# A change to a kernel

A Trainium2 kernel in Tile. Each change is traced through the code before it is run; then its result is given, and at the end why.

## The inputs

From the reference program:

~~~python
D_MODEL = 1024
BATCH = 1
SEQ = 256
DEPTH = 2
N_HEADS = 16
HEAD_DIM = D_MODEL // N_HEADS
D_FF = ((8 * D_MODEL // 3 + 127) // 128) * 128
CONV_WIDTH = 3
CHUNK = 64
Q_BLOCK = 128
N_A_LAYERS = DEPTH // 2
N_B_LAYERS = DEPTH - N_A_LAYERS
RMS_EPS = 1e-6
FORGET_BIAS = 3.0
N_MIXERS = 2
N_ATTN_LAYERS = (DEPTH + 1) // 2
N_REC_LAYERS = DEPTH // 2
HEAD_DIM_2 = 64
N_HEADS_2 = D_MODEL // HEAD_DIM_2
N_KV_HEADS = 2
GROUP = N_HEADS_2 // N_KV_HEADS
ATTN_WIDTH = N_HEADS_2 * HEAD_DIM_2
KV_WIDTH = N_KV_HEADS * HEAD_DIM_2
ATTN_IN = 2 * ATTN_WIDTH + 2 * KV_WIDTH
WINDOW = 128
ATTN_BLOCK = 128
ROPE_THETA = 500000.0
ROPE_DIM = HEAD_DIM_2 // 4
REC_HEADS = 8
REC_KEY_DIM = 128
REC_VALUE_DIM = D_MODEL // REC_HEADS
FORGET_DIM = REC_HEADS * REC_KEY_DIM
REC_WIDTH = REC_HEADS * REC_VALUE_DIM
REC_IN = 2 * FORGET_DIM + 2 * REC_WIDTH
REC_CHUNK = 32
NORM_EPS = 1e-6
_drawn_inputs = setup_inputs
def setup_inputs(seed=0):
    out = dict(first_inputs(seed))
    for name, value in second_inputs(seed + 1).items():
        if name != "x":
            out[name + "_2"] = value
    return out
def setup_inputs(seed=0):
    import zlib
    import numpy as np
    out = dict(_drawn_inputs(seed))
    spreads = {}
    factors = {'pre_norm_w_2': 3.141,
     'post_norm_w_2': 4.831,
     'attn_sinks_2': 5.254,
     'rec_lb_logits_2': 2.802,
     'rec_gnorm_w_2': 27.207,
     'attn_b_out_2': 8.0}
    for name, (base, spread) in spreads.items():
        noise = np.random.default_rng([zlib.crc32(name.encode()), seed]).standard_normal(out[name].shape)
        drawn = base * np.exp(spread * noise) if base else spread * noise
        out[name] = __import__('jax').numpy.asarray(drawn.astype(out[name].dtype))
    for name, factor in factors.items():
        out[name] = (out[name] * factor).astype(out[name].dtype)
    return out
~~~

## The kernel

This version passes the check below. Parts that the changes do not touch are left out, as marked.

~~~python
from contextlib import ExitStack
import numpy as np
import concourse.bass as bass
import concourse.tile as tile
from concourse import mybir
from concourse._compat import with_exitstack
F32 = mybir.dt.float32
F32R = mybir.dt.float32r
BF16 = mybir.dt.bfloat16
U8 = mybir.dt.uint8
I32 = mybir.dt.int32
AF = mybir.ActivationFunctionType
ALU = mybir.AluOpType
AX = mybir.AxisListType
P = 128
T = 256
D = 1024
KC = D // P
H = 16
DH = 64
DFF = 2816
NFF = DFF // P
EPS = 1e-6
NEG = -1.0e30
PCOLS = {}
_off = 0
for _n, _w in (
    ("sb_pre", 8), ("sb_post", 8), ("kv_g", 8), ("fox_pre", 8), ("fox_post", 8),
    ("ffn_pre0", 8), ("ffn_pre1", 8), ("ffn_post0", 8), ("ffn_post1", 8),
    ("pre2_0", 8), ("pre2_1", 8), ("post2_0", 8), ("post2_1", 8), ("b_out", 8),
    ("lg0", 8), ("lg1", 8), ("bq", 8), ("bz", 8), ("bk", 1), ("bv", 1),
    ("gn", 1), ("sinks", 16), ("b_f", 1),
    ("cw0", 4 * 2 * NFF), ("cw1", 4 * 2 * NFF),
):
    PCOLS[_n] = (_off, _w)
    _off += _w
NPAR = _off
LEVELS = (1, 2, 4, 8, 16, 32, 64)
FULL = 3
@with_exitstack
def tile_model(
    ctx: ExitStack, tc, x_t, par, pos, cf, cb, cm,
    w_qkv, w_o, w_kv, w_f, w_fq, w_fo, w_up, w_dn, w_ain, w_aout, w_rin, w_rout,
    out, dbg=None,
):
    nc = tc.nc
    V, S, G, PE = nc.vector, nc.scalar, nc.gpsimd, nc.tensor
    const = ctx.enter_context(tc.tile_pool(name="const", bufs=1))
    wraw = ctx.enter_context(tc.tile_pool(name="wraw", bufs=3))
    wspl = ctx.enter_context(tc.tile_pool(name="wspl", bufs=7))
    big = ctx.enter_context(tc.tile_pool(name="big", bufs=2))
    tmp = ctx.enter_context(tc.tile_pool(name="tmp", bufs=2))
    psum = ctx.enter_context(tc.tile_pool(name="psum", bufs=6, space=bass.MemoryType.PSUM))
    def bank(shape=(P, 2, T)):
        return psum.tile(list(shape), F32, tag="b", name="bank")
    def act_set(dt, name):
        return big.tile([P, KC, T], dt, tag="set", name=name, bufs=6)
    def t2(name, shape=(P, 2, T), dt=F32):
        return tmp.tile(list(shape), dt, tag="t2", name=name, bufs=16)
    hx = big.tile([P, KC, T], F32, tag="h", name="hx", bufs=2)
    pt = const.tile([P, NPAR], F32, name="pt")
    cft = const.tile([P, 4 * P + 2], F32, name="cft")
    cbt = const.tile([P, 9 * P + H], BF16, name="cbt")
    cmt = const.tile([P, FULL + 2, P], U8, name="cmt")
    rc, rs, rcq, rsq = [const.tile([P, T], F32, name=n) for n in ("rc", "rs", "rcq", "rsq")]
    wfh = const.tile([P, KC, H], F32R, name="wfh")
    wfl = const.tile([P, KC, H], F32R, name="wfl")
    mhalf = const.tile([P, 1], F32, name="mhalf")
    warm = const.tile([P, T], BF16, name="warm")
    negtri_r = const.tile([P, P], F32R, name="negtri_r")
    NP0 = 160
    def first_loads():
        nc.scalar.dma_start(pt[:, 0:NP0], par[:, 0:NP0])
        raws = feed.start()
        for q in range(4):
            nc.sync.dma_start(hx[:, 2 * q:2 * q + 2], x_t[:, 2 * q:2 * q + 2])
            for i in range(2):
                c = slice(q * 512, q * 512 + 512)
                (nc.scalar if q == 0 and i == 0 else nc.sync).dma_start(raws[i][:, c], srcs[i][:, c])
        V.memset(mhalf, -0.5)
        V.memset(warm, 1.0)
    def more_loads():
        nc.sync.dma_start(cft, cf)
        feed.load()
        nc.sync.dma_start(pt[:, NP0:], par[:, NP0:])
        stage = act_set(F32, "stage").rearrange("p c t -> p (c t)")
        nc.sync.dma_start(stage[:, 0:9 * P + H], cb)
        stage2 = act_set(F32, "stage2").rearrange("p c t -> p (c t)")
        nm = (FULL + 2) * P
        nc.sync.dma_start(stage2[:, 0:nm], cm)
        wf = stage2[:, nm:nm + P]
        nc.sync.dma_start(wf, w_f)
        nc.sync.dma_start(rcq.bitcast(I32), pos)
        def casts():
            V.tensor_copy(cbt, stage[:, 0:9 * P + H])
            V.tensor_copy(negtri_r, negtri)
        def later():
            V.tensor_copy(cmt.rearrange("p a b -> p (a b)"), stage2[:, 0:nm])
            split2(wf.rearrange("p (k c) -> p k c", k=KC), wfh, wfl)
        return casts, later
    ident = cft[:, 0:P]
    ones_d = cft[:, P:2 * P]
    negtri = cft[:, 2 * P:3 * P]
    negone = cft[:, 3 * P:4 * P]
    invf = cft[:, 4 * P:4 * P + 1]
    rsgn = cft[:, 4 * P + 1:4 * P + 2]
    identb = cbt[:, 0:P]
    m_strict = cbt[:, P:2 * P]
    m_causal = cbt[:, 2 * P:3 * P]
    m_gqa = cbt[:, 3 * P:6 * P]
    m_fox = cbt[:, 6 * P:9 * P]
    sel = cbt[:, 9 * P:9 * P + H]
    def pc(name, i=0, n=1):
        o, w = PCOLS[name]
        return pt[:, o + i:o + i + n]
    NH = 7
    NR = 3
    POOL_EVERY = 2
    srcs = []
    for g in range(4):
        srcs += [w_qkv[3 * g + i] for i in range(3)]
    srcs += [w_o[i] for i in range(4)]
    def ffn_srcs(layer):
        r, d = [], 0
        for j in range(NFF):
            r.append(w_up[layer, j])
            if j >= 5 and j % 2 == 1:
                r.append(w_dn[layer, d])
                d += 1
        r += [w_dn[layer, i] for i in range(d, NFF // 2)]
        return r
    srcs += ffn_srcs(0)
    for g in range(4):
        srcs += {0: [w_kv[i] for i in range(4)] + [w_fq[0]], 1: [w_fq[1]]}.get(g, [w_kv[2 * g], w_fq[g], w_kv[2 * g + 1]])
    srcs += [w_fo[i] for i in range(4)]
    srcs += ffn_srcs(1)
    srcs += [w_ain[i] for i in (0, 1, 5, 2, 6, 3, 7, 4, 8)]
    srcs += [w_aout[i] for i in range(4)]
    RIN = ("F0", "U0", "V0", "F1", "U1", "Z0", "V1", "F2", "U2", "Z1", "F3", "U3", "V2", "Z2", "V3", "Z3")
    srcs += [w_rin[4 * int(n[1]) + "FUVZ".index(n[0])] for n in RIN]
    srcs += [w_rout[i] for i in range(4)]
    NG = len(srcs)
    class Feed:
        def __init__(self):
            self.raw, self.hi, self.lo = {}, {}, {}
            self.loaded = 0
            self.pieces = 0
            self.split = 0
            self.pool = 0
            self.taken = 0
            self.done = set()
            self.late = None
        def load(self):
            while self.loaded < NG and self.loaded < self.split // 2 + NR and self.late is None:
                i = self.loaded
                self.raw[i] = wraw.tile([P, 2048], F32, tag="raw", name="raw")
                nc.sync.dma_start(self.raw[i], srcs[i])
                self.loaded += 1
        def start(self):
            for i in range(2):
                self.raw[i] = wraw.tile([P, 2048], F32, tag="raw", name="raw")
            self.loaded, self.pieces = 2, 4
            for p in range(4):
                self.hi[p] = wspl.tile([P, 1024], F32R, tag="whi", name="whi")
                self.lo[p] = wspl.tile([P, 1024], F32R, tag="wlo", name="wlo")
            return [self.raw[i] for i in range(2)]
        def quarter(self, q):
            for i in range(2):
                p, c = 2 * i + q // 2, slice(q % 2 * 512, q % 2 * 512 + 512)
                raw = self.raw[i][:, q * 512:q * 512 + 512]
                S.copy(self.hi[p][:, c], raw)
                V.tensor_tensor(self.lo[p][:, c], raw, self.hi[p][:, c].bitcast(F32), op=ALU.subtract)
            self.split = q + 1
        def flush(self):
            if self.late is not None:
                p, raw = self.late
                V.tensor_tensor(self.lo[p], raw, self.hi[p].bitcast(F32), op=ALU.subtract)
                self.late = None
        def pump(self, n=1):
            for _ in range(n):
# ... lines 181 to 186 left out
                self.hi[p] = wspl.tile([P, 1024], F32R, tag="whi", name="whi")
                self.lo[p] = wspl.tile([P, 1024], F32R, tag="wlo", name="wlo")
                raw = self.raw[i][:, half * 1024:half * 1024 + 1024]
                S.copy(self.hi[p], raw)
                if self.pool > 0 and p % POOL_EVERY == POOL_EVERY - 1:
                    G.tensor_tensor(self.lo[p], raw, self.hi[p].bitcast(F32), op=ALU.subtract)
                else:
                    self.late = (p, raw)
                self.pieces += 1
                self.split = self.pieces
        def need(self, p):
            while self.pieces <= p:
                q = self.pieces
                self.pump()
                assert self.pieces > q
            if self.late is not None and self.late[0] == p:
                self.flush()
    feed = Feed()
    class Gran:
        def __init__(self, k):
            self.i = feed.taken
            self.k = k // 2
            feed.taken += 1
            self.t = {}
        def get(self, k):
            half, kk = divmod(k, self.k)
            p = 2 * self.i + half
            if p not in self.t:
                feed.need(p)
                self.t[p] = [x[p].rearrange("p (k c) -> p k c", k=self.k) for x in (feed.hi, feed.lo)]
            return [x[:, kk] for x in self.t[p]]
        def end(self, half):
            feed.done.add(2 * self.i + half)
    class Lazy:
        def __init__(self, f):
            self.f, self.v = f, None
        def __call__(self):
            if self.v is None:
                self.v = self.f()
            return self.v
    def mm3(o, wh, wl, ah, al, first, last, tok=False, part=None):
        ps = [(wh, ah), (wl, ah), (wh, al)]
        for i in {None: (0, 1, 2), 0: (0, 1), 1: (2,)}[part]:
            w, x_ = ps[i][::-1] if tok else ps[i]
            PE.matmul(o, w, x_, start=(first and i == 0), stop=(last and i == 2), skip_group_check=True)
    def cols_unit(gr, bk, a, j, k, tok, part=None):
        def f():
# ... lines 234 to 244 left out
    def cols(a, tok=False, then=None):
        gr, bk = Gran(KC), Lazy(bank)
        us = [cols_unit(gr, bk, a, j, k, tok) for k in range(KC) for j in range(2)]
        if then is not None:
            us.append(lambda: then(bk()))
        return us
    def cols_outer(a, toks):
        gs = [(Gran(KC), Lazy(bank)) for _ in toks]
        per = [[cols_unit(gr, bk, a, j, k, tok, part) for part in range(2)
                for (gr, bk), tok in zip(gs, toks) for j in range(2)] for k in range(KC)]
        return per, [bk for _, bk in gs]
    def rows_unit(gr, acc, kk, c, act, first, last):
        def f():
            wh, wl = gr.get(kk)
            ah, al = act
            cs = slice(c * P, (c + 1) * P)
            mm3(acc()[c // 2][:, c % 2], wh[:, cs], wl[:, cs], ah, al, first and c % 2 == 0, last)
            if c == KC - 1:
                gr.end(kk)
        return f
    def rows(acc, acts, first=False):
        gr = Gran(2)
        return [rows_unit(gr, acc, kk, c, acts[kk], first and kk == 0, False)
                for kk in range(2) for c in range(KC)]
    def rows_last(acc, acts):
        gr = Gran(2)
        return [[rows_unit(gr, acc, kk, c, acts[kk], False, kk == 1) for kk in range(2)]
                for c in range(KC)]
# ... lines 273 to 281 left out
    cnt = [0]
    def run(units, slots=(), pool=0):
        n, m, done = len(units), len(slots), 0
        for i, u in enumerate(units):
            while done < m and done * n <= i * m:
                for f in slots[done]:
                    f()
                done += 1
            u()
            cnt[0] += 1
            feed.pool = pool - i
            if cnt[0] % 4 == 0:
                feed.pump()
        feed.pool = 0
        for sl in slots[done:]:
            for f in sl:
                f()
    def pipeline(items, stride, offs, start=lambda i: 0):
        m = len(items) - 1
        slots = [[] for _ in range(start(m) + m * stride + offs[max(len(st) for st in items) - 1] + 1)]
        for i, st in enumerate(items):
            for s, f in enumerate(st):
                slots[start(i) + i * stride + offs[s]].append(f)
        return slots
    def place(slots, n, unit, stages, step=1):
        at = -(-(unit + 1) * len(slots) // n)
        for i, f in enumerate(stages):
            slots[at + i * step].append(f)
    LOGEXP = "natural_log_exp_and_others"
    WARM = (11, 14)
    def keep_warm(n):
        b = bank((P, T))
        for _ in range(n):
            PE.matmul(b, warm[:, 0:P], warm, start=True, stop=True, skip_group_check=True)
    class SumSq:
        def __init__(self):
            self.run, self.tail, self.b = None, [], None
        def add(self, src, bias=0.0, tail=False):
            sq = tmp.tile([P, T], F32, tag="sq", name="sq", bufs=5)
# ... lines 321 to 325 left out
            else:
                nr = tmp.tile([P, T], F32, tag="sqr", name="sqr", bufs=2)
                G.tensor_tensor(nr, self.run, sq, op=ALU.add)
                self.run = nr
        def join(self):
            x, y = self.tail
            V.tensor_tensor(x, x, y, op=ALU.add)
            self.tail = [x]
        def cols(self, last):
            first = self.b is None
            xs = [self.run] if first else []
            if first:
                self.b = bank((P, 2, P))
            if last:
                xs += self.tail
            for i, x_ in enumerate(xs):
                for t in range(2):
                    PE.matmul(self.b[:, t], x_[:, t * P:(t + 1) * P], ones_d, start=(first and i == 0 and t == 0),
                              stop=(last and i == len(xs) - 1), skip_group_check=True)
    def rms_of(b, n, scale=1.0):
        r = tmp.tile([P, n], F32, tag="rcol", name="rcol", bufs=4)
        V.tensor_scalar(r, b[:, :, 0], scale, EPS, op0=ALU.mult, op1=ALU.add)
        G.tensor_tensor(r, r, mhalf.to_broadcast([P, n]), op=ALU.pow)
        return r
    def rms_rows(r):
        n = r.shape[1]
        b = bank((P, n * P))
        for i in range(n):
            PE.matmul(b[:, i * P:(i + 1) * P], r[:, i:i + 1].to_broadcast([P, P]), ident, start=(i == 0), stop=True, skip_group_check=True)
        return b
    def enter(chunk, gains, toks, table=None, before=None):
        sets = [(act_set(F32R, "ah"), act_set(F32R, "al")) for _ in gains]
        per, bks = cols_outer(sets[0], toks)
        ssq = SumSq()
        hs = []
        def split_hi(s, c):
            S.activation(sets[s][0][:, c], hs[c], AF.Copy, scale=pc(gains[s], c))
        def split_lo(s, c):
            ah, al = sets[s]
            V.scalar_tensor_tensor(al[:, c], hs[c], pc(gains[s], c), ah[:, c].bitcast(F32),
                                   op0=ALU.mult, op1=ALU.subtract)
        def products(c):
            for u in per[c]:
                u()
                cnt[0] += 1
        for c in range(KC + 1):
            if c < KC:
                if before is not None and c % 2 == 0:
                    before(c // 2)
                hs.append(chunk(c))
                split_hi(0, c)
            if c > 0:
                split_lo(0, c - 1)
                ssq.add(hs[c - 1])
                products(c - 1)
        rstd = tmp.tile([P, T], F32, tag="rstd", name="rstd", bufs=2)
        rcol = Lazy(lambda: rms_of(ssq.b, 2))
        box = {}
        def inv():
            rcol()
            if table is not None:
                S.preload_act_table_set(table)
        def rows_mm():
            box[0] = rms_rows(rcol())
        sl = [[], [lambda: ssq.cols(True)], [inv], [], [rows_mm], [lambda: V.tensor_copy(rstd, box[0])]]
        for s in range(1, len(gains)):
            sl += [[lambda c=c: split_hi(s, c), lambda c=c: split_lo(s, c)] for c in range(KC)]
        return sets, rstd, rcol, [b() for b in bks], sl
    def leave(h, acc, last_units, g, bias=None, last=False):
        ssq = SumSq()
        hn = big.tile([P, KC, T], F32, tag="h", name="hn", bufs=2)
        for i, c in enumerate((0, 2, 4, 6, 1, 3, 5, 7)):
            for u in last_units[c]:
                u()
            y = acc()[c // 2][:, c % 2]
            ssq.add(y, 0.0 if bias is None else pc(bias, c), i > 4)
            if bias is None:
                V.tensor_scalar(hn[:, c], y, pc(g, c), None, op0=ALU.mult)
            else:
                V.tensor_scalar(hn[:, c], y, pc(bias, c), pc(g, c), op0=ALU.add, op1=ALU.mult)
            if i == KC - 2:
                ssq.join()
        ssq.cols(False)
        keep_warm(2)
        ssq.cols(True)
        r = rms_of(ssq.b, 2)
        feed.pump(2)
        keep_warm(WARM[0])
        rb = rms_rows(r)
        if last:
            rs_ = tmp.tile([P, T], F32, tag="rstd", name="rb", bufs=2)
            S.copy(rs_, rb)
            for E, c, n in ((V, 0, 2), (G, 2, 1), (V, 3, 2), (G, 5, 1), (V, 6, 1), (V, 7, 1)):
                c = slice(c, c + n)
                t = t2("rt", (P, n, T))
                rr = (rs_ if E is G else rb).rearrange("p (o t) -> p o t", o=1).to_broadcast([P, n, T])
                E.tensor_tensor(t, hn[:, c], rr, op=ALU.mult)
                E.tensor_tensor(t, t, h[:, c], op=ALU.add)
                (nc.scalar if E is G else nc.sync).dma_start(out[:, c], t)
            return
        keep_warm(WARM[1])
        def chunk(c):
            t = tmp.tile([P, T], F32, tag="rt", name="rt", bufs=2)
            V.tensor_tensor(t, hn[:, c], rb, op=ALU.mult)
            V.tensor_tensor(hn[:, c], t, h[:, c], op=ALU.add)
            return hn[:, c]
        return hn, chunk
    def bc2(r):
        return r.rearrange("p (o t) -> p o t", o=1).to_broadcast([P, 2, T])
    def split2(src, hi, lo):
        S.copy(hi, src)
        V.tensor_tensor(lo, src, hi.bitcast(F32), op=ALU.subtract)
    def split_stages(src, hi, lo):
        return [lambda: S.copy(hi, src()),
                lambda: V.tensor_tensor(lo, src(), hi.bitcast(F32), op=ALU.subtract)]
    def acc_banks():
        return [bank() for _ in range(4)]
    dbgs = [0]
    def debug(h):
        if dbg is not None:
            nc.sync.dma_start(dbg[dbgs[0]], h)
            dbgs[0] += 1
# ... lines 448 to 450 left out
    MAGIC = 1.5 * 2.0 ** 23
    def rope_angles():
        ang, n = t2("ang", (P, T)), t2("rn", (P, T))
        def s0():
            V.tensor_copy(ang, rcq.bitcast(I32))
            V.tensor_scalar(ang, ang, invf, None, op0=ALU.mult)
            V.tensor_scalar(n, ang, float(1 / (2 * np.pi)), MAGIC, op0=ALU.mult, op1=ALU.add)
        def s1():
            V.tensor_scalar(n, n, MAGIC, None, op0=ALU.subtract)
            V.scalar_tensor_tensor(rs, n, -TWO_PI_1, ang, op0=ALU.mult, op1=ALU.add)
            V.scalar_tensor_tensor(rs, n, -TWO_PI_2, rs, op0=ALU.mult, op1=ALU.add)
        def s2():
            V.scalar_tensor_tensor(rs, n, -TWO_PI_3, rs, op0=ALU.mult, op1=ALU.add)
            V.tensor_scalar(rs, rs, 3.1415925, -3.1415925, op0=ALU.min, op1=ALU.max)
        def s3():
            S.activation(rc, rs, AF.Abs)
        def s4():
            V.tensor_scalar(rc, rc, -1.0, float(np.pi / 2), op0=ALU.mult, op1=ALU.add)
        return [s0, s1, s2, s3, s4]
    def rope_sines():
        S.preload_act_table_set("trig_and_small")
        S.activation(rs, rs, AF.Sin)
        S.activation(rc, rc, AF.Sin)
    def rope_tables():
        V.tensor_scalar(rs, rs, rsgn, None, op0=ALU.mult)
        V.tensor_scalar(rcq, rc, 0.125, None, op0=ALU.mult)
        V.tensor_scalar(rsq, rs, 0.125, None, op0=ALU.mult)
    lbA = const.tile([P, KC], F32, name="lbA")
    lbC = const.tile([P, KC], F32, name="lbC")
    lbD = const.tile([P, KC], F32, name="lbD")
    def lower_bounds():
        w = tmp.tile([P, 8, KC], F32, tag="lb", name="lb", bufs=1)
        l0, l1 = pc("lg0", 0, 8), pc("lg1", 0, 8)
        def s0():
            V.tensor_tensor(w[:, 0], l0, l1, op=ALU.max)
            V.tensor_tensor(w[:, 1], l0, w[:, 0], op=ALU.subtract)
            V.tensor_tensor(w[:, 2], l1, w[:, 0], op=ALU.subtract)
        def s1():
            S.activation(w[:, 1:3], w[:, 1:3], AF.Exp)
        def s2():
            V.tensor_tensor(w[:, 3], w[:, 1], w[:, 2], op=ALU.add)
            V.reciprocal(w[:, 3], w[:, 3])
        def s3():
            V.tensor_tensor(w[:, 1], w[:, 1], w[:, 3], op=ALU.mult)
            V.tensor_tensor(w[:, 2], w[:, 2], w[:, 3], op=ALU.mult)
        def s4():
            V.tensor_tensor(w[:, 4], w[:, 1], w[:, 2], op=ALU.add)
            V.tensor_tensor(w[:, 4], w[:, 4], w[:, 1], op=ALU.subtract)
        def s5():
            V.tensor_scalar(w[:, 5], w[:, 4], -1.0, 1.0, op0=ALU.mult, op1=ALU.add)
        def s6():
            for src, dst in ((w[:, 4], lbA), (w[:, 5], lbC)):
                V.tensor_scalar(dst, src, 2.0 ** -60, None, op0=ALU.max)
                V.tensor_scalar(src, src, 2.0 ** -60, NEG, op0=ALU.is_lt, op1=ALU.mult)
        def s7():
            for dst in (lbA, lbC):
                S.activation(dst, dst, AF.Ln)
        def s8():
            for src, dst in ((w[:, 4], lbA), (w[:, 5], lbC)):
                V.tensor_tensor(dst, dst, src, op=ALU.add)
        def s9():
            V.tensor_tensor(lbD, lbA, lbC, op=ALU.subtract)
        return [s0, s1, s2, s3, s4, s5, s6, s7, s8, s9]
    def pv(heads):
        b = bank((P, T))
        for s in range(2):
            for i, (v, w) in enumerate(heads):
                PE.matmul(b[64 * i:64 * i + 64, s * P:T], v(s), w()[:, s * T:(s + 1) * T - s * P], start=(s == 0),
                          stop=(s == 1), skip_group_check=True)
        return b
    LO = G
    STICK = (5, (0, 1, 3, 4, 5, 7, 8, 10, 11, 12))
    def stick(h, chunk):
        (a,), rstd, rcol, (bq, bk), sl = enter(chunk, ["sb_pre"], [False, False], LOGEXP, feed.quarter)
        oh, ol = act_set(F32R, "oh"), act_set(F32R, "ol")
        Q, K, W, OB, pair = {}, {}, {}, {}, {}
        def ev_q(g, b):
            Q[g] = t2("q")
            V.scalar_tensor_tensor(Q[g], b, 0.125, bc2(rstd), op0=ALU.mult, op1=ALU.mult)
        def ev_k(g, b):
            K[g] = t2("k")
            V.tensor_tensor(K[g], b, bc2(rstd), op=ALU.mult)
        def ev_v(g, b):
            W[g] = t2("v")
            for tt in range(2):
                S.activation(W[g][:, tt], b[:, tt], AF.Copy, scale=rcol()[:, tt:tt + 1])
        n = T + P
        def head(g, c, hh):
            o = 64 * hh
            st = {}
            def z_mm():
                ks, qs = K[g][o:o + 64, c], Q[g][o:o + 64, c]
                z = st["z"] = bank((P, 512))
                PE.matmul(z[:, 0:T], ks[:, 0:P], qs, start=True, stop=False, skip_group_check=True)
                PE.matmul(z[:, T:n], ks[:, P:T], qs[:, P:T], start=False, stop=False, skip_group_check=True)
                PE.matmul(z[:, 0:P], identb, m_strict, start=False, stop=False, skip_group_check=True)
                PE.matmul(z[:, T:n], identb, m_strict, start=False, stop=True, skip_group_check=True)
            def softplus():
                e = st["e"] = t2("e", (P, n))
                S.activation(e, st["z"][:, :n], AF.Abs)
                S.activation(e, e, AF.Exp, scale=-1.0)
                S.activation(e, e, AF.Ln, bias=1.0)
            def softplus2():
                sp = st["sp"] = t2("sp", (P, n))
                V.scalar_tensor_tensor(sp, st["z"][:, :n], 0.0, st["e"], op0=ALU.max, op1=ALU.add)
            def split_hi():
                st["hi"] = t2("sph", (P, n), F32R)
                S.copy(st["hi"], st["sp"])
            def split_lo():
                st["lo"] = t2("spl", (P, n), F32R)
                LO.tensor_tensor(st["lo"], st["sp"], st["hi"].bitcast(F32), op=ALU.subtract)
            def later_mm():
                z, sp = st["z"], st["sp"]
                PE.matmul(z[:, P:T], negone, sp[:, T:n], start=False, stop=False, skip_group_check=True)
                PE.matmul(z[:, 0:n], negtri_r, st["hi"], start=False, stop=False, skip_group_check=True)
                PE.matmul(z[:, 0:n], negtri_r, st["lo"], start=False, stop=True, skip_group_check=True)
            def weights():
                at = st["at"] = t2("at", (P, n))
                S.activation(at, st["z"][:, :n], AF.Exp)
            pair.setdefault((g, c), []).append((lambda s: W[g][:, s, c * P + o:c * P + o + 64], lambda: st["at"]))
            def pv_mm():
                OB[g, c] = pv(pair[g, c])
            r = [z_mm, softplus, softplus2, split_hi, split_lo, later_mm, weights]
            return r + ([pv_mm] + split_stages(lambda: OB[g, c], oh[:, 2 * g + c], ol[:, 2 * g + c]) if hh else [])
        run(cols(a, True, lambda b: ev_v(0, b)), sl + [[lambda: ev_q(0, bq)], [lambda: ev_k(0, bk)], [casts], []])
        acc = Lazy(acc_banks)
        kcs = [(oh[:, c], ol[:, c]) for c in range(KC)]
        us = []
        for g in range(1, 4):
            us += (cols(a, False, lambda b, g=g: ev_q(g, b)) + cols(a, False, lambda b, g=g: ev_k(g, b))
                   + cols(a, True, lambda b, g=g: ev_v(g, b)))
        for i in range(3):
            us += rows(acc, kcs[2 * i:2 * i + 2], i == 0)
        heads = [head(g, c, hh) for g in range(4) for c in range(2) for hh in range(2)]
        slots = pipeline(heads, *STICK)
        slots[20].append(later)
        for i, f in enumerate(lower_bounds() + rope_angles()):
            slots[28 + i].append(f)
        slots[-1].append(rope_sines)
        run(us, slots, len(us) - 16)
        return leave(h, acc, rows_last(acc, kcs[6:8]), "sb_post")
    def ffn(h, chunk, layer, side=()):
        (a,), rstd, _, bs, sl = enter(chunk, [f"ffn_pre{layer}"], [False, False], "gelu_apprx_tanh_and_others")
        cw = f"cw{layer}"
        acts = {}
        def conv(b, j):
            u, cv, ge, gu = t2("u"), t2("cv"), t2("ge", (P, T)), t2("gu", (P, T))
            if j % 4 == 0:
                acts["t"] = act_set(F32R, "hl")
            hi, lo = [acts["t"][:, 2 * (j % 4) + i] for i in range(2)]
            acts[j] = (hi, lo)
            def tap(s, t):
                i = 4 * (2 * j + s)
                n = 2 - t
                V.scalar_tensor_tensor(cv[:, s, n:T], u[:, s, 0:T - n], pc(cw, i + t), cv[:, s, n:T],
                                       op0=ALU.mult, op1=ALU.add)
            def s0():
                V.tensor_tensor(u, b, bc2(rstd), op=ALU.mult)
            def s1():
                for s in range(2):
                    i = 4 * (2 * j + s)
                    S.activation(cv[:, s], u[:, s], AF.Identity, scale=pc(cw, i + 2), bias=pc(cw, i + 3))
            def s2():
                tap(0, 1)
                tap(0, 0)
            def s3():
                S.activation(ge, cv[:, 0], AF.Gelu_apprx_tanh)
                tap(1, 1)
                tap(1, 0)
            def s4():
                V.tensor_tensor(gu, ge, cv[:, 1], op=ALU.mult)
            def s5():
                S.copy(hi, gu)
            def s6():
                V.tensor_tensor(lo, gu, hi.bitcast(F32), op=ALU.subtract)
            pend.extend([s0, s1, s2, s3, s4, s5, s6])
        pend = []
        def go(us):
            sl = [[f] for f in pend]
            pend.clear()
            run(us, sl, len(us) if j < NFF - 1 else 0)
        conv(bs[0], 0)
        conv(bs[1], 1)
        first = list(pend)
        pend[:] = [f for x in sl for f in x] + [f for x in zip(first[:7], first[7:]) for f in x]
        acc = Lazy(acc_banks)
        d = 0
        for j in range(2, NFF):
            if j == 12:
                pend.extend(side)
            go(cols(a, False, lambda b: conv(b, j)))
            if j % 2 == 1 and j >= 5:
                go(rows(acc, [acts[2 * d], acts[2 * d + 1]], d == 0))
                d += 1
# ... lines 645 to 648 left out
    def soft_pair(mask, zf, sinks, vs_of, done):
        st = {}
        w = [tmp.tile([P, 2, 2], F32, tag=f"nm{i}", name="nm", bufs=3) if i in (0, 1, 3) or sinks is not None else None
             for i in range(4)]
        n = T + P
        def z_mm():
            z = st["z"] = psum.tile([P, 2, 512], F32, tag="zz", name="zz", bufs=1)
            for i in range(2):
                PE.matmul(z[:, i, 0:n], identb, mask, start=True, stop=False, skip_group_check=True)
            fs = [zf(i) for i in range(2)]
            for j in range(len(fs[0])):
                for i in range(2):
                    c, x, y = fs[i][j]
                    PE.matmul(z[:, i, c], x, y, start=False, stop=(j == len(fs[0]) - 1), skip_group_check=True)
        def row_max():
            z = st["z"]
            neg = sinks is None
            V.reduce_max(w[0][:, 0], z[:, :, 0:P], axis=AX.X, negate=neg)
            V.reduce_max(w[0][:, 1], z[:, :, P:n], axis=AX.X, negate=neg)
            if not neg:
                nb = sinks[2].rearrange("p (o h) -> p o h", o=1).to_broadcast([P, 2, 2])
                V.scalar_tensor_tensor(w[0], w[0], -1.0, nb, op0=ALU.mult, op1=ALU.min)
        def exps(i):
            z = st["z"]
            p = st["p", i] = t2("p", (P, n))
            if sinks is not None:
                S.activation(w[2][:, :, i], w[0][:, :, i], AF.Exp, bias=sinks[i])
            for t, c in enumerate((slice(0, P), slice(P, n))):
                S.activation(p[:, c], z[:, i, c], AF.Exp, bias=w[0][:, t, i:i + 1], accum_out=w[1][:, t, i:i + 1])
        def norm():
            if sinks is not None:
                V.tensor_tensor(w[1], w[1], w[2], op=ALU.add)
            V.reciprocal(w[3], w[1])
            for i in range(2):
                p = st["p", i]
                V.tensor_scalar(p[:, 0:P], p[:, 0:P], w[3][:, 0, i:i + 1], None, op0=ALU.mult)
                V.tensor_scalar(p[:, P:], p[:, P:], w[3][:, 1, i:i + 1], None, op0=ALU.mult)
        def tr(i):
            p = st["p", i]
            tb = st["tb", i] = bank((P, 3, P))
            for j in range(3):
                PE.transpose(tb[:, j], p[:, j * P:(j + 1) * P], ident)
        def tr2(i):
            st["pT", i] = t2("pT", (P, T + P))
            S.copy(st["pT", i].rearrange("p (j t) -> p j t", j=3), st["tb", i])
        def pv_mm():
            done(pv([(lambda s, i=i: vs_of(i, s), lambda i=i: st["pT", i]) for i in range(2)]))
        return [z_mm, row_max, lambda: exps(0), lambda: exps(1), norm,
                lambda: tr(0), lambda: tr2(0), lambda: tr(1), lambda: tr2(1), pv_mm]
    FOX = (10, (0, 2, 4, 6, 8, 11, 12, 13, 14, 16, 17, 18))
    def fox(h, chunk):
# ... lines 700 to 702 left out
        def ev_q(g, b):
            Q[g] = t2("q")
            V.scalar_tensor_tensor(Q[g], b, 0.125, bc2(rstd), op0=ALU.mult, op1=ALU.mult)
        def ev_k(g, b):
            K[g] = t2("k")
            V.tensor_tensor(K[g], b, bc2(rstd), op=ALU.mult)
        def ev_v(g, b):
            W[g] = t2("v")
            for tt in range(2):
                S.activation(W[g][:, tt], b[:, tt], AF.Copy, scale=rcol()[:, tt:tt + 1])
# ... lines 713 to 715 left out
        g3 = tmp.tile([P, T], BF16, tag="g3", name="g3", bufs=1)
        xf, ef, one = t2("xf", (P, T)), t2("ef", (P, T)), t2("one", (P, T))
        def gate0():
            V.tensor_tensor(xf[:H], bf[:H], rstd[:H], op=ALU.mult)
            V.tensor_scalar(xf[:H], xf[:H], pc("b_f")[:H], -1.0, op0=ALU.add, op1=ALU.mult)
            V.memset(one[:H], 1.0)
            V.memset(g3, 0.0)
        def gate1():
            S.activation(ef[:H], xf[:H], AF.Abs)
            S.activation(ef[:H], ef[:H], AF.Exp, scale=-1.0)
            S.activation(ef[:H], ef[:H], AF.Ln, bias=1.0)
        def gate2():
            V.scalar_tensor_tensor(ef[:H], xf[:H], 0.0, ef[:H], op0=ALU.max, op1=ALU.add)
            V.tensor_tensor_scan(xf[:H], one[:H], ef[:H], 0.0, op0=ALU.mult, op1=ALU.add)
        def gate3():
            V.tensor_copy(g3[0:H], xf[:H])
            V.tensor_copy(ef[:H], g3[0:H])
            V.tensor_tensor(xf[:H], xf[:H], ef[:H], op=ALU.subtract)
        def gate4():
            V.tensor_copy(g3[32:32 + H], xf[:H])
            V.tensor_copy(ef[:H], g3[32:32 + H])
            V.tensor_tensor(xf[:H], xf[:H], ef[:H], op=ALU.subtract)
            V.tensor_copy(g3[64:64 + H], xf[:H])
        def heads(g, c):
            def zf(i):
                o, hd = 64 * i, 4 * g + 2 * c + i
                ks, qs = K[g][o:o + 64, c], Q[g][o:o + 64, c]
                sl = sel[0:96, hd:hd + 1].to_broadcast([96, P])
                c0, c1 = slice(0, P), slice(P, T + P)
                return [(c0, sl, g3[0:96, 0:P]), (c1, sl, g3[0:96, :]), (c0, qs[:, 0:P], ks[:, 0:P]), (c1, qs[:, P:T], ks)]
            def vs_of(i, s_):
                return W[g][:, s_, c * P + 64 * i:c * P + 64 * i + 64]
            return soft_pair(m_fox, zf, None, vs_of, lambda b: OB.__setitem__((g, c), b)) + split_stages(
                lambda: OB[g, c], oh[:, 2 * g + c], ol[:, 2 * g + c])
# ... lines 750 to 761 left out
        for i in range(3):
            us += rows(acc, kcs[2 * i:2 * i + 2], i == 0)
        run(us, pipeline([heads(g, c) for g in range(4) for c in range(2)], *FOX), len(us) - 16)
        return leave(h, acc, rows_last(acc, kcs[6:8]), "fox_post")
    SHUF = [((i + 8) % 16 if i < 16 else i) for i in range(32)]
    def silu_stages(dst, u, name, last=V):
        e = t2(name)
        return [lambda: S.activation(e, u, AF.Abs), lambda: S.activation(e, e, AF.Exp, scale=-1.0),
                lambda: S.activation(e, e, AF.Ln, bias=1.0), lambda: V.scalar_tensor_tensor(e, u, 0.0, e, op0=ALU.min, op1=ALU.subtract),
                lambda: S.activation(e, e, AF.Exp), lambda: last.tensor_tensor(dst, u, e, op=ALU.mult)]
    GQ = (7, (0, 1, 3, 4, 6, 8, 9, 10, 11, 12, 13, 14, 15), 10)
    def gqa(h, chunk):
# ... lines 774 to 776 left out
        kv = tmp.tile([P, 2, T], F32, tag="st0", name="kv", bufs=1)
        krv = tmp.tile([P, 2, T], F32, tag="st1", name="krv", bufs=1)
        nsink = tmp.tile([P, H], F32, tag="nsink", name="nsink", bufs=1)
# ... lines 780 to 783 left out
        def ev_kv(b):
            V.tensor_tensor(kv, b, bc2(rstd), op=ALU.mult)
            V.tensor_scalar(kv[:, 0], kv[:, 0], pc("bk"), None, op0=ALU.add)
            V.tensor_scalar(kv[:, 1], kv[:, 1], pc("bv"), None, op0=ALU.add)
        def rot_k():
            ksh = t2("ksh", (P, T))
            V.stream_shuffle(ksh, kv[:, 0], SHUF)
            V.tensor_tensor(ksh, ksh, rs, op=ALU.mult)
            V.tensor_tensor(kr, kv[:, 0], rc, op=ALU.mult)
            V.tensor_tensor(kr, kr, ksh, op=ALU.add)
        def tr_v():
            vb = bank((P, 2, P))
            for tt in range(2):
                PE.transpose(vb[:, tt], kv[:, 1, tt * P:(tt + 1) * P], ident)
            V.tensor_copy(vt, vb)
        def ev_z(g, b):
            u = t2("zu")
            f = silu_stages(zs[:, 2 * g:2 * g + 2], u, "ze", G)
            def bias():
                for c in range(2):
                    V.tensor_scalar(u[:, c], u[:, c], pc("bz", 2 * g + c), None, op0=ALU.add)
            silu[g] = [lambda: V.tensor_tensor(u, b, bc2(rstd), op=ALU.mult), bias] + f
        def ev_q(g, b):
            q, qs_ = t2("q"), t2("qsh")
            Q[g] = q
            def bias():
                for c in range(2):
                    V.tensor_scalar(q[:, c], q[:, c], pc("bq", 2 * g + c), None, op0=ALU.add)
            def rot():
                V.tensor_tensor(qs_, qs_, bc2(rsq), op=ALU.mult)
                V.tensor_tensor(q, q, bc2(rcq), op=ALU.mult)
            rope[g] = [lambda: V.tensor_tensor(q, b, bc2(rstd), op=ALU.mult), bias,
                       lambda: V.stream_shuffle(qs_, q, SHUF), rot,
                       lambda: V.tensor_tensor(q, q, qs_, op=ALU.add), lambda: ready.add(g)]
        def heads(g, c):
            j = 2 * g + c
            y = {}
            def zf(i):
                assert g in ready
                q, o = Q[g], 64 * i
                return [(slice(0, P), q[o:o + 64, c, 0:P], kr[o:o + 64, 0:P]), (slice(P, T + P), q[o:o + 64, c, P:T], kr[o:o + 64, :])]
            def gated():
                y[0] = t2("y", (P, T))
                V.tensor_tensor(y[0], OB[j], zs[:, j], op=ALU.mult)
            sinks = [pc("sinks", 8 * i + j) for i in range(2)] + [nsink[:, 2 * j:2 * j + 2]]
            return soft_pair(m_gqa, zf, sinks, lambda i, s_: vt[:, s_, 64 * i:64 * i + 64], lambda b: OB.__setitem__(j, b)) + [
                gated] + split_stages(lambda: y[0], oh[:, j], ol[:, j])
        def q_of(g):
            return [lambda k=k: rope[g][k]() for k in range(6)]
        def z_of(g):
            return [lambda k=k: silu[g][k]() for k in range(8)]
        ev_q(0, bq)
        run(cols(a, False, lambda b: ev_z(0, b)), sl + [[lambda: ev_kv(bkv)], [rope[0][0]], [rope[0][1]], [rot_k]], 99)
        us, ends = [], []
        for g in range(1, 4):
            us += cols(a, False, lambda b, g=g: ev_q(g, b))
            ends.append((len(us) - 1, q_of(g)))
            us += cols(a, False, lambda b, g=g: ev_z(g, b))
            ends.append((len(us) - 1, z_of(g)))
        acc = Lazy(acc_banks)
        kcs = [(oh[:, c], ol[:, c]) for c in range(KC)]
        for i in range(3):
            us += rows(acc, kcs[2 * i:2 * i + 2], i == 0)
        slots = pipeline([heads(g, c) for g in range(4) for c in range(2)], GQ[0], GQ[1], lambda i: GQ[2])
        place(slots, len(us), 0, [tr_v] + q_of(0)[2:])
        place(slots, len(us), 1, z_of(0))
        for unit, stages in ends:
            place(slots, len(us), unit, stages)
        run(us, slots, len(us) - 16)
        return leave(h, acc, rows_last(acc, kcs[6:8]), "post2_0", bias="b_out")
    REC = (6, (1, 5, 10, 13), (3, 6, 9, 13, 16, 18, 20, 22, 24), (24, 82, 138, 192))
    def hgrn(h, chunk):
        sts = []
        for i in range(2):
            st = tmp.tile([P, 2, 3, P], F32, tag=f"st{i}", name=f"st{i}", bufs=1)
            G.memset(st, 0.0)
            sts.append(st)
        (a,), rstd, rcol, (bf, bq), sl = enter(chunk, ["pre2_1"], [False, False])
        oh, ol = act_set(F32R, "oh"), act_set(F32R, "ol")
        F, U, W, ZU, ready = {}, {}, {}, {}, set()
        def ev(d, g, b):
            if g not in d:
                d[g] = t2("ev")
            V.tensor_tensor(d[g], b, bc2(rstd), op=ALU.mult)
        def ev_v(g, b):
            W[g] = t2("v")
            for tt in range(2):
                S.activation(W[g][:, tt], b[:, tt], AF.Copy, scale=rcol()[:, tt:tt + 1])
            ready.add(("v", g))
        states = [act_set(F32, "state") for _ in range(2)]
        def rec(g):
            st = sts[g % 2]
            X = {}
            kk, pp, rr, q = [states[g % 2][:, 2 * i:2 * i + 2] for i in range(4)]
            def gates():
                l, ls = t2("l"), t2("ls")
                def g1():
                    V.scalar_tensor_tensor(ls, F[g], 0.0, l, op0=ALU.min, op1=ALU.subtract)
                    V.tensor_tensor(F[g], ls, F[g], op=ALU.subtract)
                def g2():
                    G.memset(rr, 0.0)
                    for c in range(2):
                        i = 2 * g + c
                        S.activation(l[:, c], ls[:, c], AF.Abs, scale=-1.0, bias=lbD[:, i:i + 1])
                        V.tensor_scalar(pp[:, c], ls[:, c], lbC[:, i:i + 1], lbA[:, i:i + 1], op0=ALU.add, op1=ALU.max)
                def g3():
                    for c in range(2):
                        i = 2 * g + c
                        S.activation(kk[:, c], F[g][:, c], AF.Exp, bias=lbC[:, i:i + 1])
                return [lambda: S.activation(l, F[g], AF.Abs), lambda: S.activation(l, l, AF.Exp, scale=-1.0),
                        lambda: S.activation(l, l, AF.Ln, bias=1.0), g1, g2,
                        lambda: S.activation(l, l, AF.Exp, scale=-1.0), lambda: S.activation(l, l, AF.Ln, bias=1.0),
                        g3, lambda: G.tensor_tensor(pp, pp, l, op=ALU.add), lambda: ready.add(("k", g))]
            def query():
                return silu_stages(q, U[g], "qe", G) + [lambda: ready.add(("q", g))]
            def scores(lhs, rhs):
                b = bank((P, 2, 2, P))
                for c in range(2):
                    for tt in range(2):
                        s_ = slice(tt * P, (tt + 1) * P)
                        PE.matmul(b[:, c, tt], lhs[:, c, s_], rhs[:, c, s_], start=(c == 0 and tt == 0), stop=True, skip_group_check=True)
                return b
            def select(b, mask):
                mk = cmt[:, mask].rearrange("p (o t) -> p o t", o=1).to_broadcast([P, 2, P])
                for c in range(2):
                    V.copy_predicated(st[:, c, 0:3:2], mk, b[:, c])
            def diag_mm():
                assert ("k", g) in ready and ("q", g) in ready
                X["b", -1] = scores(kk, q)
            def views(li):
                m = (LEVELS + (P,))[li]
                def halves(t_):
                    r_ = t_.rearrange("p c (b two m) -> p (c b) two m", two=2, m=m)
                    return r_[:, :, 0], r_[:, :, 1]
                return m, halves
# ... lines 919 to 943 left out
            def lev_mm(li):
                def f():
# ... lines 946 to 948 left out
                    elif li < len(LEVELS):
                        m, b = LEVELS[li], X["b", FULL]
                        for c in range(2):
                            for tt in range(2):
                                for s_ in range(0, P, 2 * m):
                                    t = tt * P + s_
                                    PE.matmul(b[s_:s_ + m, c, tt, s_ + m:s_ + 2 * m], qk[:, c, t:t + m], qk[:, c, t + m:t + 2 * m],
                                              start=True, stop=True, skip_group_check=True)
                    else:
                        b = X["b", li] = bank((P, 2, P))
                        for c in range(2):
                            PE.matmul(b[:, c], qk[:, c, 0:P], qk[:, c, P:T], start=(c == 0), stop=True, skip_group_check=True)
                return f
            def lev_sel(li):
                def f():
                    if li < FULL:
                        select(X["b", li], li if li >= 0 else FULL + 1)
                    elif li == len(LEVELS) - 1:
                        select(X["b", FULL], FULL)
                    elif li == len(LEVELS):
                        S.copy(st[:, :, 1], X["b", li])
                return f
            def out_mm():
                ob = X["ob"] = bank()
                v = W[g]
                assert ("v", g) in ready
                for c in range(2):
                    vs = slice(c * P, (c + 1) * P)
                    PE.matmul(ob[:, c], v[:, 0, vs], st[:, c, 0:2].rearrange("p a t -> p (a t)"), start=(c == 0), stop=False, skip_group_check=True)
                    PE.matmul(ob[:, c, P:T], v[:, 1, vs], st[:, c, 2], start=False, stop=True, skip_group_check=True)
            def out_sq():
                X["sq"] = t2("osq")
                S.activation(X["sq"], X["ob"], AF.Square)
            def out_rms():
                sq = X["sq"]
                b = bank((P, 4, 2))
                for i in range(4):
                    PE.matmul(b[:, i], sq[:, i // 2, (i % 2) * P:(i % 2 + 1) * P], ones_d[:, 0:2], start=(i == 0), stop=True, skip_group_check=True)
                X["rc"] = rms_of(b, 4, float(D // P))
            def out_row():
                X["rb"] = rms_rows(X["rc"])
            def out_row2():
                X["rn"] = t2("orn")
                S.copy(X["rn"].rearrange("p c t -> p (c t)"), X["rb"])
            def out_norm():
                y = X["y"] = t2("y")
                V.scalar_tensor_tensor(y, X["ob"], pc("gn"), X["rn"], op0=ALU.mult, op1=ALU.mult)
            def out_gate():
                assert ("z", g) in ready
                G.tensor_tensor(X["y"], X["y"], ZU[g], op=ALU.mult)
            c = slice(2 * g, 2 * g + 2)
            body = {0: [diag_mm], 3: [lev_sel(-1)]}
            def at(k, f):
                body.setdefault(k, []).append(f)
            nl = len(LEVELS) + 1
            for i in range(nl):
                for k, f in zip(REC[1], (lev_exp, lev_mul, lev_mm, lev_sel)):
                    at(REC[0] * i + k, f(i))
            end = REC[0] * (nl - 1) + REC[1][-1]
            for k, f in zip(REC[2], [out_mm, out_sq, out_rms, out_row, out_row2, out_norm, out_gate]
                            + split_stages(lambda: X["y"], oh[:, c], ol[:, c])):
                at(end + k, f)
# ... lines 1011 to 1013 left out
        def ev_z(g, b):
            u, ZU[g] = t2("zu"), t2("zs")
            return [lambda: V.tensor_tensor(u, b, bc2(rstd), op=ALU.mult)] + silu_stages(ZU[g], u, "ze", G) + [
                lambda: ready.add(("z", g))]
# ... lines 1018 to 1036 left out
        n = len(us)
        slots = [[] for _ in range(n)]
        for g in range(4):
            for k, fs in recs[g][2].items():
                slots[min(REC[3][g] + k, n - 1)] += fs
        def start(at, f, step):
            def go():
                for i, x in enumerate(f()):
                    slots[at + i * step].append(x)
            slots[at].insert(0, go)
        for at, f, step in late:
            start(at, f, step)
        run(us, slots, 16)
        leave(h, acc, rows_last(acc, kcs[6:8]), "post2_1", last=True)
    with tc.manual_schedule():
# ... lines 1052 to 1059 left out
def _vec(a):
    return a.reshape(8, P).T
def _cols(w, order):
    k = w.shape[0] // P
    w = np.concatenate([w[:, s:s + n] for s, n in order], axis=1)
    g = w.shape[1] // 256
    return np.ascontiguousarray(w.reshape(k, P, g, 256).transpose(2, 1, 0, 3)).reshape(g, P, k * 256)
def _rows(w):
    g = w.shape[0] // 256
    return np.ascontiguousarray(w.reshape(g, 2, P, 1024).transpose(0, 2, 1, 3)).reshape(g, P, 2048)
# ... lines 1070 to 1084 left out
    after = np.where(i[None, :] > i[:, None], 0.0, NEG)
# ... lines 1086 to 1096 left out
def _arrays(x, sb_pre_g, sb_w_qkv, sb_w_o, sb_post_g, kv_norm_g, w_kvf, b_f, fox_pre_g, fox_w_q,
# ... lines 1098 to 1101 left out
    def put(name, a):
        o, w = PCOLS[name]
        par[:a.shape[0], o:o + w] = a
# ... lines 1105 to 1126 left out
    up = [(c * DFF + j * P, P) for j in range(NFF) for c in range(2)]
    heads = [(b + DH * (8 * s + j), DH) for b in (0, 1280) for j in range(8) for s in range(2)]
    ain = [(1024, 256)] + heads
    rin = [(c * 1024 + g * 256, 256) for g in range(4) for c in (1, 0, 2, 3)]
    wao = attn_w_out_2[0].reshape(2, 8, DH, D).transpose(1, 0, 2, 3).reshape(D, D)
# ... lines 1132 to 1146 left out
_OUTS = [((P, KC, T), "float32")]
def kernel(**inputs):
# ... lines 1149 to 1153 left out
    for name, a in host.items():
        arrays[f"in_{name}_dram"] = a
        args.append(nc.dram_tensor(f"in_{name}_dram", a.shape, mybir.dt.from_np(a.dtype), kind="ExternalInput").ap())
    for i, (shape, dtype) in enumerate(_OUTS):
        dt = mybir.dt.from_np(np.dtype(dtype))
        args.append(nc.dram_tensor(f"out_{i}_dram", shape, dt, kind="ExternalOutput").ap())
# ... lines 1160 to 1165 left out
~~~

## The check

Each version is built for the chip and then run in the instruction-level simulator with its race detector on. The run must end, and the outputs must be finite and agree with the reference within bounds. A version can fail by a data race, a semaphore race, a deadlock, NaN or inf, wrong values, a read of memory that it has not written, or a refusal by the build. The simulator fills memory that was never written with NaN and refuses most reads of bytes that still belong to an earlier tile. Tile gives a tile its slot at its first write; tiles of one tag take their slots in the order in which the code first writes them, while other ready work may be reordered; a deadlock over slots is found when the kernel is built. The race detector takes semaphore waits and drains, with what follows from them, as order. Queue order serves between TensorE's matmuls and transposes, except in the row-tile case below; on another engine it does not order a compute instruction's write after an earlier compute instruction's read, whatever the distance. It also counts as data races, when nothing orders them, two engines on one PSUM bank and 32-partition quadrant, reads included; two matmuls from different row tiles of one tiling mode into one bank and quadrant; and two Pool instructions in which different Q7 cores both read or both write the same 16 partitions, the cores being counted from each operand's start partition. A wait on an engine's compute instruction covers its earlier compute instructions. Most reads of SBUF or PSUM bytes last written under another tensor's name are refused, padding included.

## Change 1, to the kernel above

~~~diff
--- before.py
+++ after.py
@@ -67,7 +67,6 @@
     wfl = const.tile([P, KC, H], F32R, name="wfl")
     mhalf = const.tile([P, 1], F32, name="mhalf")
     warm = const.tile([P, T], BF16, name="warm")
-    negtri_r = const.tile([P, P], F32R, name="negtri_r")
     NP0 = 160
     def first_loads():
         nc.scalar.dma_start(pt[:, 0:NP0], par[:, 0:NP0])
@@ -93,7 +92,6 @@
         nc.sync.dma_start(rcq.bitcast(I32), pos)
         def casts():
             V.tensor_copy(cbt, stage[:, 0:9 * P + H])
-            V.tensor_copy(negtri_r, negtri)
         def later():
             V.tensor_copy(cmt.rearrange("p a b -> p (a b)"), stage2[:, 0:nm])
             split2(wf.rearrange("p (k c) -> p k c", k=KC), wfh, wfl)
@@ -518,8 +516,6 @@
                 PE.matmul(b[64 * i:64 * i + 64, s * P:T], v(s), w()[:, s * T:(s + 1) * T - s * P], start=(s == 0),
                           stop=(s == 1), skip_group_check=True)
         return b
-    LO = G
-    STICK = (5, (0, 1, 3, 4, 5, 7, 8, 10, 11, 12))
     def stick(h, chunk):
         (a,), rstd, rcol, (bq, bk), sl = enter(chunk, ["sb_pre"], [False, False], LOGEXP, feed.quarter)
         oh, ol = act_set(F32R, "oh"), act_set(F32R, "ol")
@@ -553,24 +549,18 @@
             def softplus2():
                 sp = st["sp"] = t2("sp", (P, n))
                 V.scalar_tensor_tensor(sp, st["z"][:, :n], 0.0, st["e"], op0=ALU.max, op1=ALU.add)
-            def split_hi():
-                st["hi"] = t2("sph", (P, n), F32R)
-                S.copy(st["hi"], st["sp"])
-            def split_lo():
-                st["lo"] = t2("spl", (P, n), F32R)
-                LO.tensor_tensor(st["lo"], st["sp"], st["hi"].bitcast(F32), op=ALU.subtract)
             def later_mm():
                 z, sp = st["z"], st["sp"]
+                PE.matmul(z[:, 0:T], negtri, sp[:, 0:T], start=False, stop=False, skip_group_check=True)
                 PE.matmul(z[:, P:T], negone, sp[:, T:n], start=False, stop=False, skip_group_check=True)
-                PE.matmul(z[:, 0:n], negtri_r, st["hi"], start=False, stop=False, skip_group_check=True)
-                PE.matmul(z[:, 0:n], negtri_r, st["lo"], start=False, stop=True, skip_group_check=True)
+                PE.matmul(z[:, T:n], negtri, sp[:, T:n], start=False, stop=True, skip_group_check=True)
             def weights():
                 at = st["at"] = t2("at", (P, n))
                 S.activation(at, st["z"][:, :n], AF.Exp)
             pair.setdefault((g, c), []).append((lambda s: W[g][:, s, c * P + o:c * P + o + 64], lambda: st["at"]))
             def pv_mm():
                 OB[g, c] = pv(pair[g, c])
-            r = [z_mm, softplus, softplus2, split_hi, split_lo, later_mm, weights]
+            r = [z_mm, softplus, softplus2, later_mm, weights]
             return r + ([pv_mm] + split_stages(lambda: OB[g, c], oh[:, 2 * g + c], ol[:, 2 * g + c]) if hh else [])
         run(cols(a, True, lambda b: ev_v(0, b)), sl + [[lambda: ev_q(0, bq)], [lambda: ev_k(0, bk)], [casts], []])
         acc = Lazy(acc_banks)
@@ -582,7 +572,7 @@
         for i in range(3):
             us += rows(acc, kcs[2 * i:2 * i + 2], i == 0)
         heads = [head(g, c, hh) for g in range(4) for c in range(2) for hh in range(2)]
-        slots = pipeline(heads, *STICK)
+        slots = pipeline(heads, 5, (0, 1, 3, 5, 6, 8, 9, 10))
         slots[20].append(later)
         for i, f in enumerate(lower_bounds() + rope_angles()):
             slots[28 + i].append(f)
@@ -851,7 +841,7 @@
             place(slots, len(us), unit, stages)
         run(us, slots, len(us) - 16)
         return leave(h, acc, rows_last(acc, kcs[6:8]), "post2_0", bias="b_out")
-    REC = (6, (1, 5, 10, 13), (3, 6, 9, 13, 16, 18, 20, 22, 24), (24, 82, 138, 192))
+    REC = (6, (1, 5, 10, 13), (2, 5, 7, 11, 13, 15, 17, 19, 21), (32, 86, 140, 192))
     def hgrn(h, chunk):
         sts = []
         for i in range(2):
~~~

### Trace

1. The diff, hunk by hunk.
 - `negtri_r` ([P, P] F32R, pool `const`) is removed.
 - Its cast in `casts()` is removed.
 - The names `LO` and `STICK` are removed.
 - In `stick`, `split_hi` and `split_lo` go, with their two `t2` tiles `sph` and `spl` (tag "t2", 16 slots). `later_mm` becomes three F32 matmuls on bank `z`, and `r` shrinks from seven stages to five.
 - The pipeline becomes stride 5, offsets `(0, 1, 3, 5, 6, 8, 9, 10)`.
 - `REC` changes its output offsets to `(2, 5, 7, 11, 13, 15, 17, 19, 21)` and its group starts to `(32, 86, 140, 192)`. Level stride and level offsets stay.

2. Removed names. In the printed lines `negtri_r` is read only by the old `later_mm`, `LO` only by `split_lo`, and `STICK` only by the `pipeline` call. All three readers are replaced in the diff. Omitted lines could in principle name them; nothing printed suggests it. Closed on the printed lines.

3. New operands. `negtri = cft[:, 2 * P:3 * P]` is an F32 view of `cft`, written by `nc.sync.dma_start(cft, cf)` under that same tile. `sp` is an F32 `t2` tile of [P, 384]. The old line `PE.matmul(z[:, P:T], negone, sp[:, T:n], ...)` already has this form: F32 from `cft` against F32 `sp`, both operands in SBUF, output in PSUM. The widths are 256, 128 and 128 columns, all under 512, and `z` is one 2 KiB bank. Legal.

4. Do the three products cover what the split pair covered? The old pair added negtri·(hi+lo) to columns 0:384. The new calls add negtri·sp to `z[:, 0:T]` (0:256) and to `z[:, T:n]` (256:384). Together that is 0:384, each column once. The `negone` product on 128:256 is kept. Sliced columns of `z` and `sp` match in both negtri calls. hi+lo approximates `sp`, so a direct F32 product is no less exact.

5. Accumulation bits. `z_mm` opens with `start=True` on `z[:, 0:T]`, which clears the whole bank's bits and sets columns 0:256. The next call, with `start=False`, overwrites 256:384 and sets those bits. All three later products use `start=False`, so they add to set columns; `softplus` and `softplus2` only read. The Trainium skill's PSUM page says that non-TensorE accesses do not alter the bits, and that `last_mm` has no effect. The early `stop=True` in `z_mm` is therefore harmless. Values hold.

6. Stage count against offsets. An even head has 5 stages at 0, 1, 3, 5, 6. An odd head has 5+3 = 8, using all 8 offsets up to 10. `pipeline` makes 15·5 + 10 + 1 = 86 slots and the last index is 75+10 = 85. `later` sits at slot 20; lower bounds and rope angles (10+5) at 28..42; `rope_sines` at 85. All are in range. In slot order `sp` is written at offset 3 and read at 5, `at` is written at 6, and the pair's `pv_mm` comes at 8 of the odd head, after both exponentials.

7. Are Q, K and W set before the heads use them? Each `cols` has 16+1 units, so three groups make 153 units, and 48 row units bring 201. Slot s runs before unit ⌈s·201/86⌉.
 - Group 1: K[1] ends at unit 33; head 4 at slot 20 runs before unit 47.
 - Group 2: K[2] ends at unit 84; slot 40 runs before unit 94.
 - Group 3: K[3] ends at unit 135; slot 60 runs before unit 141.
 - W[3] ends at unit 152; head 13's `pv_mm` at slot 73 runs before unit 171.
 No dictionary miss arises.

8. Are `oh`/`ol` ready for the rows? The third `rows` call starts at unit 185 and reads chunks 4 and 5. Chunk 5 comes from head 11, whose low part is at slot 65, before unit 152. Chunks 6 and 7 are used by `rows_last`, after `run` has drained slot 85. Closed.

9. PSUM slots of tag "b" (six) in the tight region. The accumulators are first written at units 153, 155, 157 and 159.
 - At unit 153 z12 and z13 are live; `weights` of head 12 (slot 66) is issued before unit 155. At unit 159: four accumulators plus z13, five banks.
 - Slot 70: z14 makes six. Slot 71: z13's last reader.
 - Slot 73: output bank of pair 6, six again.
 - Slot 75: head 13's last split stage is appended before head 14's products and head 15's `z_mm`, so the output bank's last reader precedes z15's first write. Six.
 - Slot 81 ends z15; slot 83 opens the last output bank.
 Could z15 wait on something behind it? Its slot depends on a reader already issued, so no cycle forms. The `z` lifetime dropped from 8 slots to 6, which eases the earlier part too.

10. `t2` slots. Two tiles per head vanish, `sp` still ends at offset 5, and the `at` pair lives from 6 to 13 against 8 to 15 before. Demand falls. SBUF shrinks by 512 bytes per partition for `negtri_r`.

11. ScalarE order. The last Exp of the heads is at slot 81, while `rope_sines` switches the table at 85, after it. The VectorE copy that `casts()` lost had only `negtri_r` as product, so no other reader loses an ordering.

12. `REC` output chain. `end` is 6·7+13 = 55. The nine offsets match seven output stages plus two split stages. They keep strict order: `out_mm` 57, square 60, rms 62, row 66, row copy 68, norm 70, gate 72, splits 74 and 76. The level copy into `st` is at 55, before `out_mm` at 57.

13. Readiness asserts in `hgrn`. The starts move later for groups 0 to 2 and stay for 3, so `diag_mm` cannot lose its "k" or "q". `out_mm` moves 82→89, 140→143, 196→197, 250→249. `out_gate` moves 99→104, 157→158, 213→212, 267→264. The lines building `us` and `late` are left out. From `RIN`, with 17 units per column block after V0, V3 would end near 203 and Z2 near 186, Z3 near 220. That leaves about 26 and 44 slots for the eight silu stages, ample for a step of 3.

14. Shared state of groups g and g+2. `st` of group 0 is last read at 89 and group 2 first writes it at 143; group 1's at 143, group 3's at 195. For `states`, group 1's last `lev_mul` goes from 129 to 133. F3 would end near unit 135 by the same count, and `rr` is rewritten at the fifth gate stage after it. Group 0's ends at 79, with F2 near 84. The margin is thin, and the exact gate times are in omitted lines, but it stays positive.

15. PSUM in `hgrn`. With four accumulators from about 221, group 2's `ob` ends at 210. Group 3 holds the shared level bank 220..241, one bank 244..247, then `ob` from 249 with the rms or row bank beside it: six at most. The final split at 268 is at the estimated last slot or is clamped to `n - 1`, in order of body keys. Closed as far as printed.

16. Weighing. The attention change preserves the arithmetic and loosens resources. The riskiest access is group 3's rewrite of group 1's `states` after the later start; the count of 133 against 135 and beyond closes it, subject to the omitted gate times. No certain fault was found; a pass is forecast.

Verdict before the run: it passes the check (chance of passing: 90 in 100).

### Result

The version passed the check.

## Why change 1 passed

A near version deadlocked:

~~~text
DeadlockException: Deadlock detected!
Tile bank_1409 (needed by I-1410, InstMatmult from kernel.py::518) is waiting for a slot of tag 'b' of pool 'psum' (bufs=6); all of that tag's slots are held by bank_1296, bank_1297, bank_1298, bank_1299, bank_1336, bank_1393.
Tile raw_1481 (needed by I-1482, InstDMACopy from kernel.py::157) is waiting for a slot of tag 'raw' (without tag= or offset=, a tile's tag is its name) of pool 'wraw' (bufs=3); all of that tag's slots are held by raw_1195, raw_1312, raw_1401.
If the tiles on a line above must be live at the same time, raise bufs= for their tag or give some of them another tag.
  line 1160, in kernel: with tile.TileContext(nc) as tc:
~~~

From that version to this one (the hunks that bear on the fault; 3 others are left out):

~~~diff
--- before.py
+++ after.py
@@ -519,6 +517,4 @@
                           stop=(s == 1), skip_group_check=True)
         return b
-    LO = G
-    STICK = (5, (0, 1, 3, 4, 5, 8, 9, 11, 12, 13))
     def stick(h, chunk):
         (a,), rstd, rcol, (bq, bk), sl = enter(chunk, ["sb_pre"], [False, False], LOGEXP, feed.quarter)
@@ -554,15 +550,9 @@
                 sp = st["sp"] = t2("sp", (P, n))
                 V.scalar_tensor_tensor(sp, st["z"][:, :n], 0.0, st["e"], op0=ALU.max, op1=ALU.add)
-            def split_hi():
-                st["hi"] = t2("sph", (P, n), F32R)
-                S.copy(st["hi"], st["sp"])
-            def split_lo():
-                st["lo"] = t2("spl", (P, n), F32R)
-                LO.tensor_tensor(st["lo"], st["sp"], st["hi"].bitcast(F32), op=ALU.subtract)
             def later_mm():
                 z, sp = st["z"], st["sp"]
+                PE.matmul(z[:, 0:T], negtri, sp[:, 0:T], start=False, stop=False, skip_group_check=True)
                 PE.matmul(z[:, P:T], negone, sp[:, T:n], start=False, stop=False, skip_group_check=True)
-                PE.matmul(z[:, 0:n], negtri_r, st["hi"], start=False, stop=False, skip_group_check=True)
-                PE.matmul(z[:, 0:n], negtri_r, st["lo"], start=False, stop=True, skip_group_check=True)
+                PE.matmul(z[:, T:n], negtri, sp[:, T:n], start=False, stop=True, skip_group_check=True)
             def weights():
                 at = st["at"] = t2("at", (P, n))
@@ -571,5 +561,5 @@
             def pv_mm():
                 OB[g, c] = pv(pair[g, c])
-            r = [z_mm, softplus, softplus2, split_hi, split_lo, later_mm, weights]
+            r = [z_mm, softplus, softplus2, later_mm, weights]
             return r + ([pv_mm] + split_stages(lambda: OB[g, c], oh[:, 2 * g + c], ol[:, 2 * g + c]) if hh else [])
         run(cols(a, True, lambda b: ev_v(0, b)), sl + [[lambda: ev_q(0, bq)], [lambda: ev_k(0, bk)], [casts], []])
@@ -583,5 +573,5 @@
             us += rows(acc, kcs[2 * i:2 * i + 2], i == 0)
         heads = [head(g, c, hh) for g in range(4) for c in range(2) for hh in range(2)]
-        slots = pipeline(heads, *STICK)
+        slots = pipeline(heads, 5, (0, 1, 3, 5, 6, 8, 9, 10))
         slots[20].append(later)
         for i, f in enumerate(lower_bounds() + rope_angles()):
~~~

The tightest place is PSUM tag "b" (six slots) late in `stick`: `rows` holds four accumulators until `leave`, leaving two banks for each head's `z` and each pair's `pv` output.

The passing version holds `z` over offsets 0 to 6, runs `pv` at 8 and ends the split at 10. Head 13's output opens at slot 73: z13 ended at 71, z14 runs 70 to 76, so four + z14 + output = six. At slot 75 head 13's last split is appended before z15's `z_mm`, so six again. `pipeline(heads, 5, (0, 1, 3, 5, 6, 8, 9, 10))` keeps this.

The near version held `z` over 0 to 9 and ran `pv` at 11. z14 spans 70 to 79 and z15 opens at 75, so head 13's output at 76 needs a seventh bank. The message fits: bank_1296 to bank_1299 are consecutive like `acc_banks`; bank_1336 and bank_1393 are likely z14 and z15; bank_1409 is the output that the matmul in `pv` (line 518) writes first. z14's `later_mm` (78) and `weights` (79) follow that `pv` in code order, so nothing frees a bank. The `raw` wait is likely downstream.

The deciding rule is six slots for tag "b", taken at first write, with each engine's instructions kept in code order by `tc.manual_schedule()` (code and message). The kernel before the change ran head 13's `pv` at slot 75 before z15, so the output got the sixth bank.

On a chip. No chip run of this version is shown, and a pass in the simulator leaves that open.

The trace in hindsight. The forecast was right. Step 9 decided it: its counts at slots 70, 73, 75, 81 and 83 recount correctly, and it names the append order that lets z15 follow the split.

Step 10 is false in "`sp` still ends at offset 5": the old `later_mm`, at offset 7, also read `sp[:, T:n]`, so the last read moves from 7 to 5. Its conclusion of lower demand stands.

Steps 13 to 15 rested on the left-out lines building `us`, `late` and the level stages. The pass settles the doubts over readiness asserts and build-time bank deadlock for this version; the thin `states` margin in step 14 is shown harmless in the simulator only.

To carry over. When pipeline offsets change around a full PSUM tag, count live tiles at each first write, in append order within the slot, with the long-lived accumulators included. Check that the instruction releasing a slot does not stand behind the one waiting for it.
